# A change to a kernel

A Trainium2 kernel in raw Bass. Each change is traced through the code before it is run; then its result is given, and at the end why.

## The inputs

From the reference program:

~~~python
D_MODEL = 1024
BATCH = 1
SEQ = 128
DEPTH = 1
DEC_BATCH = 1
DEC_SEQ = 2048
PAST_LEN = 256
GRID_W = 64
MIX_POOL = D_MODEL // 2
POOL_WINDOWS = (2, 4, 8, 16)
N_POOL_GROUPS = len(POOL_WINDOWS)
POOL_GROUP_CH = MIX_POOL // N_POOL_GROUPS
SSD_INNER = D_MODEL - MIX_POOL
SSD_HEAD_DIM = 64
SSD_HEADS = SSD_INNER // SSD_HEAD_DIM
SSD_GROUPS = 2
SSD_STATE = 128
CONV_K = 5
CHUNK = 128
CONV_DIM = SSD_INNER + 2 * SSD_GROUPS * SSD_STATE
D_IN_PROJ = MIX_POOL + SSD_INNER + CONV_DIM + 2 * SSD_HEADS
N_EXPERTS = 16
EXPERT_FF = D_MODEL
CAPACITY_FACTOR = 2
N_MOD = 6
POS_BASE = 10000.0
EPS = 1e-6
kernel_name = 'hybrid_pool_ssd_ec_diffusion_step'
~~~

The reference program's inputs, by name, type and shape:

~~~text
x_prompt: float32 [1, 128, 1024]
x_sample: float32 [1, 2048, 1024]
state_ssm_fwd: float32 [1, 1, 8, 64, 128]
state_ssm_bwd: float32 [1, 1, 8, 64, 128]
c: float32 [1, 1024]
c_ctx: float32 [1024]
norm_mix_g: float32 [1, 1024]
w_ada: float32 [1, 1024, 6144]
b_ada: float32 [1, 6144]
w_in: float32 [1, 1024, 2064]
pool_w: float32 [1, 4, 128, 128]
pool_scale: float32 [1, 512]
conv_w: float32 [1, 5, 1024]
conv_b: float32 [1, 1024]
a_log_fwd: float32 [1, 8]
a_log_bwd: float32 [1, 8]
dt_bias_fwd: float32 [1, 8]
dt_bias_bwd: float32 [1, 8]
d_skip: float32 [1, 8]
ssm_norm_g: float32 [1, 512]
w_out: float32 [1, 1024, 1024]
norm_ffn_g: float32 [1, 1024]
w_router: float32 [1, 1024, 16]
w_gate: float32 [1, 16, 1024, 1024]
w_up: float32 [1, 16, 1024, 1024]
w_down: float32 [1, 16, 1024, 1024]
final_norm_g: float32 [1024]
~~~

## The kernel

This version passes the check below. Parts that the changes do not touch are left out, as marked.

~~~python
from contextlib import ExitStack
import numpy as np
import concourse.bass as bass
from concourse import mybir
F32 = mybir.dt.float32
F32R = mybir.dt.float32r
BF16 = mybir.dt.bfloat16
I32 = mybir.dt.int32
U32 = mybir.dt.uint32
ALU = mybir.AluOpType
ACT = mybir.ActivationFunctionType
AX_X = mybir.AxisListType.X
P = 128
D = 1024
KD = D // P
CTX, LAT = 128, 2048
T = CTX + LAT
NT = T // P
# ... lines 19 to 22 left out
HH = 2 * H
NE = 16
CAP_L, CAP_C = 2 * LAT // NE, 2 * CTX // NE
ROWS = CAP_L + CAP_C
# ... lines 27 to 32 left out
C_LAT, C_CTX, G_MIX, G_FFN, G_FIN, G_SSM, S_POOL, B_CONV, W_CONV = 0, 8, 16, 24, 32, 40, 44, 48, 56
NCOL = 96
R_DTB, R_ALOG, R_DSKIP, R_EDGE = 0, 16, 32, 40
NROW = 40 + 64
SH_A, SC_A, G_A, SH_M, SC_M, G_M = (n * KD for n in range(6))
NEG = -1.0e30
def first_tiles(i, n):
    return isinstance(i, int) and i < n
def over_tiles(eng, count, tasks, lead=2):
# ... lines 42 to 61 left out
def hold(eng, settled, *waits):
    regs = [(s, v if isinstance(v, int) else eng.to_reg(v)) for s, v in waits]
    if any(not isinstance(v, int) for _, v in regs):
        eng.wait_ge(settled, 1)
    for s, v in regs:
        eng.wait_ge(s, v)
class Chain:
    def __init__(self, eng, sem):
        self.eng, self.sem = eng, sem
        self.total, self.per, self.last = 0, 0, -1
    def start(self, i):
        if isinstance(i, int):
            self.total += self.per * (i - self.last - 1)
            self.base = self.total
        else:
            self.base = self.total + (i - (self.last + 1)) * self.per
        self.n = 0
    def link(self, ins):
        self.n += 1
        ins.then_inc(self.sem, 1)
        self.eng.wait_ge(self.sem, self.base + self.n)
    def end(self, i):
        if isinstance(i, int):
            self.total += self.n
            self.per, self.last = self.n, i
        else:
            assert self.n == self.per, (self.n, self.per)
class Kit:
# ... lines 90 to 96 left out
    def sem(self, name):
        Kit.used.append(self.dma_sem(name))
        return Kit.used[-1]
# ... lines 100 to 111 left out
def modulation(nc, g, io):
    NB, RING = 12, 4
    with ExitStack() as ctx:
# ... lines 115 to 153 left out
        def _(sp):
            for dst, src in vecs:
                sp.dma_start(dst, src).then_inc(vectors_loaded, 16)
# ... lines 157 to 162 left out
        def _(pool):
            pool.memset(g.ident[:, :], 0.0).then_inc(ones_made, 1)
# ... lines 165 to 184 left out
        def _(pe):
            pe.wait_ge(vectors_loaded, 16 * len(vecs))
            pe.wait_ge(consts_made, 1)
            pe.transpose(ps_cols[:, :], pack[:, :], g.ident[0:NCOL, 0:NCOL]).then_inc(turned, 1)
            pe.transpose(ps_bada[:, :], packb[:, :], g.ident[0:MOD_T, 0:MOD_T]).then_inc(turned, 1)
# ... lines 190 to 199 left out
        def _(dve):
            dve.wait_ge(cols_copied, 3)
            dve.wait_ge(block_done, NB)
            dve.tensor_tensor(g.mod[:, :, :], ps_mod[:, :, :],
                              bada[:, :].unsqueeze(2).broadcast_to([P, MOD_T, 2]), ALU.add).then_inc(mod_chain, 1)
            dve.wait_ge(mod_chain, 1)
            for n, (scale, sc, gain) in enumerate(((g.scale_a, SC_A, G_MIX), (g.scale_m, SC_M, G_FFN))):
                gains = g.cols[:, gain:gain + 8].unsqueeze(2).broadcast_to([P, KD, 2])
                dve.tensor_tensor(scale[:, :, :], g.mod[:, sc:sc + 8, :], gains, ALU.mult).then_inc(mod_chain, 1)
                dve.wait_ge(mod_chain, 2 + 2 * n)
                dve.tensor_tensor(scale[:, :, :], scale[:, :, :], gains, ALU.add).then_inc(mod_chain, 1)
def norm1(nc, g, io, hhi, hlo):
    with ExitStack() as ctx:
# ... lines 213 to 221 left out
        settled = k.sem("settled0")
# ... lines 223 to 240 left out
        def _(sp):
            sp.nop().then_inc(settled, 1)
# ... lines 243 to 256 left out
        def _(pool):
            pool.wait_ge(settled, 1)
# ... lines 259 to 268 left out
        def _(act):
            chain = Chain(act, std_chain)
            def spread(i, b, j):
# ... lines 272 to 278 left out
                act.activation(stat[:, b, 1:2], stat[:, b, 0:1], ACT.Sqrt, bias=g.eps[:, 0:1],
                               scale=1.0 / D).then_inc(std_done, 1)
                chain.end(i)
            def split(i, b, j):
                w = 0 if first_tiles(i, 1) else 1
                act.wait_ge(xt_done, i + 1)
                if not first_tiles(i, 2):
                    act.wait_ge(lo_done, i - 1)
                for kk in range(4):
                    ins = act.activation(ht[:, b, kk, :], ps_t[:, b, kk, :], ACT.Identity,
                                         scale=g.scale_a[:, kk, w:w + 1], bias=g.mod[:, SH_A + kk, w:w + 1])
                ins.then_inc(ht_act, 1)
                act.wait_ge(ht_act, i + 1)
                act.wait_ge(ht_dve, i + 1)
                act.activation(hhi[:, :, tile_cols(i)], ht[:, b, :, :], ACT.Copy).then_inc(hi_done, 1)
# ... lines 294 to 306 left out
        def _(dve):
            dve.wait_ge(pcol_loaded, 32)
            def place(i, b, j):
# ... lines 310 to 314 left out
                dve.tensor_tensor(xin[:, b, 512:D], xin[:, b, 512:D], pcol[:, :], ALU.add).then_inc(pos_added, 1)
            def scale(i, b, j):
# ... lines 317 to 322 left out
            def split(i, b, j):
                w = 0 if first_tiles(i, 1) else 1
                dve.wait_ge(xt_done, i + 1)
                if not first_tiles(i, 2):
                    dve.wait_ge(hi_done, i - 1)
                for kk in range(4, KD):
                    ins = dve.tensor_scalar(ht[:, b, kk, :], ps_t[:, b, kk, :], g.scale_a[:, kk, w:w + 1],
                                            g.mod[:, SH_A + kk, w:w + 1], ALU.mult, ALU.add)
                ins.then_inc(ht_dve, 1)
                dve.wait_ge(hi_done, i + 1)
                dve.tensor_tensor(hlo[:, :, tile_cols(i)], ht[:, b, :, :],
                                  hhi[:, :, tile_cols(i)].bitcast(F32), ALU.subtract).then_inc(lo_done, 1)
# ... lines 335 to 337 left out
def in_projection(nc, g, io, hhi, hlo):
    Z0, P0, NCT = 8, 12, 16
    with ExitStack() as ctx:
# ... lines 341 to 349 left out
        settled = k.sem("settled1")
# ... lines 351 to 372 left out
        def _(sp):
            sp.nop().then_inc(settled, 1)
# ... lines 375 to 391 left out
        def _(pool):
            pool.wait_ge(settled, 1)
# ... lines 394 to 450 left out
        def _(act):
            def split(t, b, j, n=P):
                if isinstance(t, int) and t < 0:
                    act.wait_ge(dtw_loaded, 16)
                else:
                    act.wait_ge(w_loaded[b], j * 16 + 16)
                    if not first_tiles(t, 1):
                        act.wait_ge(macro_done, t * 5)
                act.activation(whi[:, b, :, 0:n], wraw[:, b, :, 0:n], ACT.Copy).then_inc(whi_done, 1)
            def copy_out(t, b, dst, func=ACT.Copy, M=P, ready=()):
                for s, v in ready:
                    act.wait_ge(s, v)
                for m, (_, n, uo) in enumerate(MACROS):
                    act.wait_ge(macro_done, t * 5 + (6 + m))
                    act.activation(dst[0:M, b, uo:uo + n], ps_u[0:M, m, 0:n], func).then_inc(u_done, 1)
# ... lines 466 to 494 left out
            def pool_out(t):
                gi = t - P0
                for m, (_, n, uo) in enumerate(MACROS):
                    act.wait_ge(pmm_done, 5 * gi + m + 1)
                    ins = act.activation(u[:, t % 2, uo:uo + n], ps_p[:, (5 * gi + m) % 2, 0:n], ACT.Copy,
                                         scale=g.cols[:, S_POOL + gi:S_POOL + gi + 1])
# ... lines 501 to 512 left out
        def _(dve):
            chain = Chain(dve, conv_chain)
            def split(t, b, n=P):
                dve.wait_ge(whi_done, t + 2)
                dve.tensor_tensor(wlo[:, b, :, 0:n], wraw[:, b, :, 0:n], whi[:, b, :, 0:n].bitcast(F32),
                                  ALU.subtract).then_inc(wlo_done, 1)
# ... lines 519 to 539 left out
                def link(ins):
                    pool_links[0] += 1
                    ins.then_inc(pool_chain, 1)
                    dve.wait_ge(pool_chain, pool_links[0])
# ... lines 544 to 593 left out
def decays(nc, g, io):
    with ExitStack() as ctx:
# ... lines 596 to 610 left out
        def _(pool):
            pool.memset(g.negf[:, :], 0.0).then_inc(made, 1)
            pool.memset(g.negb[:, :], 0.0).then_inc(made, 1)
            pool.tensor_copy(g.identb[:, :], g.ident[:, :]).then_inc(made, 1)
# ... lines 615 to 620 left out
        def _(act):
# ... lines 622 to 624 left out
            act.activation(e[:, :, :], mag[:, :, :], ACT.Exp, scale=-1.0).then_inc(exp_done, 1)
            for n, (_, dst) in enumerate(rows):
                act.wait_ge(row_done, n + 1)
                act.activation(dst, ps_row[:, n % 2, :], ACT.Copy).then_inc(row_copied, 1)
# ... lines 629 to 646 left out
        def _(dve):
            count = [0]
            def link(ins):
                count[0] += 1
                ins.then_inc(dch, 1)
                dve.wait_ge(dch, count[0])
            bias = g.rows[:, R_DTB:R_DTB + HH].unsqueeze(1).broadcast_to([P, NT, HH])
# ... lines 654 to 677 left out
def back_states(nc, g, io):
    N = NT - 2
    with ExitStack() as ctx:
# ... lines 681 to 687 left out
        ps_x = k.ps("ps_x", [P, 2, 512])
        ps_b = k.ps("ps_b", [P, 2, 512])
        ps_s = k.ps("ps_s", [P, 2, 512])
        settled = k.sem("settled2")
# ... lines 692 to 699 left out
        def _(pool):
            pool.wait_ge(settled, 1)
# ... lines 702 to 712 left out
        def _(sp):
            sp.nop().then_inc(settled, 1)
# ... lines 715 to 723 left out
        def _(pe):
# ... lines 725 to 729 left out
            def turn(n, b, j):
# ... lines 731 to 736 left out
                for a in range(2):
                    ins = pe.transpose(ps_b[:, b, P * a:P * a + P], xb[:, b, 4 + a, :], g.ident[:, :])
# ... lines 739 to 763 left out
        def _(dve):
            chain = Chain(dve, h_chain)
            def weigh(n, b, j):
# ... lines 767 to 770 left out
                dve.tensor_tensor(heads(xw[:, b, :]), heads(ps_x[:, b, :]), per_head(w), ALU.mult).then_inc(xw_done, 1)
            def carry(n, b, j):
# ... lines 773 to 782 left out
                dve.tensor_tensor(hb[:, 1 - b, :], tmp[:, :], ps_s[:, b, :], ALU.add).then_inc(h_done, 1)
                chain.end(n)
            over_tiles(dve, N, [(weigh, 0), (carry, 1)])
def mixer(nc, g, io):
    with ExitStack() as ctx:
# ... lines 788 to 802 left out
        wr = k.sb("wr", [P, KD, NE])
# ... lines 804 to 809 left out
        esm = k.sb("esm", [P, NE])
# ... lines 811 to 815 left out
        S = {}
# ... lines 817 to 833 left out
        def _(sp):
# ... lines 835 to 840 left out
            def load(i, b, j):
                if first_tiles(i, 2):
                    sp.wait_ge(S["wo_lo"], KD)
                else:
                    hold(sp, S["settled3"], (S["mlo_done"], i - 1), (S["ymm_done"], i - 1), (S["resid_done"], i - 1))
# ... lines 846 to 852 left out
        def _(pool):
# ... lines 854 to 861 left out
            def store(i, b, j):
                hold(pool, S["settled3"], (S["resid_done"], i + 1))
                pool.dma_start(io["x2"][tile_cols(i), :], xr[:, b, :]).then_inc(xr_stored[b], 16)
                hold(pool, S["settled3"], (S["xn_done2"], i + 1))
# ... lines 866 to 877 left out
        def _(pe):
            def part_a(i, b, j):
# ... lines 880 to 883 left out
                for a in range(4):
                    pe.transpose(b0[:, P * a:P * a + P], mt[:, b, 8 + a, :], g.ident[:, :])
                    pe.transpose(b1[:, P * a:P * a + P], mt[:, b, 4 + a, :], g.ident[:, :])
                for a in range(2):
                    ins = pe.transpose(b2[:, P * a:P * a + P], mt[:, b, 12 + a, :], g.ident[:, :])
# ... lines 889 to 909 left out
            def part_b(i, b, j):
# ... lines 911 to 941 left out
                if first_tiles(i, 1):
# ... lines 943 to 947 left out
                    for d, src in enumerate((y2, o)):
                        for a in range(4):
                            ins = pe.transpose(b67[:, d, P * a:P * a + P], src[:, P * a:P * a + P], g.ident[:, :])
                    ins.then_inc(S["so_turned"], 1)
            def part_c(i, b, j):
                pe.wait_ge(S["yn_done"], i + 1)
                for a in range(4):
                    ins = pe.transpose(b5[:, P * a:P * a + P], yn[:, P * a:P * a + P], g.ident[:, :])
# ... lines 956 to 969 left out
            def part_d(i, b, j):
# ... lines 971 to 973 left out
                for kk in range(KD):
                    ins = pe.transpose(b34[:, kk // 4, P * (kk % 4):P * (kk % 4) + P], xn[:, b, P * kk:P * kk + P],
                                       g.ident[:, :])
# ... lines 977 to 979 left out
                for kk in range(KD):
                    ins = pe.matmul(b67[:, 0, 0:NE], h2t[:, kk, :], wr[:, kk, :], start=(kk == 0), stop=(kk == KD - 1))
# ... lines 982 to 984 left out
        def _(act):
# ... lines 986 to 989 left out
            def part_a(i, b, j):
# ... lines 991 to 1007 left out
                for q in range(4):
                    act.wait_ge(S["quad_done"], i * 4 + (q + 1))
                    for hh in range(4):
                        c = T_NACUM + 8 * (q // 2) + 4 * (q % 2) + hh
                        ins = act.activation(ex[:, q, P * hh:P * hh + P], b34[:, q % 2, P * hh:P * hh + P], ACT.Exp,
                                             bias=tb[:, b, c:c + 1])
                    ins.then_inc(S["exp_done2"], 1)
            def root(i, s, n, ready, ssq, lnd, r0):
                act.wait_ge(S[ssq], i + 1)
                act.activation(s[:, 1:2], s[:, 0:1], ACT.Ln, bias=g.eps[:, 0:1], scale=1.0 / n).then_inc(S[lnd], 1)
                act.wait_ge(S[lnd], i + 1)
                act.activation(s[:, 2:3], s[:, 1:2], ACT.Exp, scale=-0.5).then_inc(S[r0], 1)
# ... lines 1020 to 1027 left out
            def part_c(i, b, j):
                act.wait_ge(S["yt_done"], i + 1)
                for a in range(4):
                    ins = act.activation(mt[:, b, 4 + a, :], b5[:, P * a:P * a + P], ACT.Copy,
                                         scale=g.cols[:, G_SSM + a:G_SSM + a + 1])
# ... lines 1033 to 1040 left out
            def part_d(i, b, j):
# ... lines 1042 to 1045 left out
                for kk in range(4):
                    ins = act.activation(h2t[:, kk, :], b34[:, 0, P * kk:P * kk + P], ACT.Identity,
                                         scale=g.scale_m[:, kk, w:w + 1], bias=g.mod[:, SH_M + kk, w:w + 1])
                ins.then_inc(S["h2_act"], 1)
                act.wait_ge(S["mx_done"], i + 1)
                act.activation(esm[:, :], b67[:, 0, 0:NE], ACT.Exp, bias=sm[:, 0:1], accum_out=sm[:, 1:2]
# ... lines 1052 to 1054 left out
        def _(dve):
# ... lines 1056 to 1075 left out
            chains = {name: Chain(dve, S[name]) for name in ("hf_chain", "comb_chain", "ynewt", "xnewt", "res_chain")}
            def newton(i, s, n, r0, name):
# ... lines 1078 to 1080 left out
                ch.link(dve.tensor_scalar(s[:, 3:4], s[:, 0:1], 1.0 / n, EPS, ALU.mult, ALU.add))
                ch.link(dve.scalar_tensor_tensor(s[:, 4:5], s[:, 2:3], s[:, 3:4], s[:, 2:3], ALU.mult, ALU.mult))
                ch.link(dve.tensor_scalar(s[:, 5:6], s[:, 4:5], -0.5, 1.5, ALU.mult, ALU.add))
                ch.link(dve.tensor_tensor(s[:, 6:7], s[:, 5:6], s[:, 2:3], ALU.mult))
                ch.end(i)
            def part_b(i, b, j):
# ... lines 1087 to 1093 left out
                else:
# ... lines 1095 to 1099 left out
                    dve.tensor_tensor(g.hf[:, 1 - b, :], y2[:, :], b2[:, :], ALU.add).then_inc(S["hf_done"], 1)
                    ch.end(i - 1)
# ... lines 1102 to 1109 left out
                ch.link(dve.tensor_tensor(y[:, :], y[:, :], y2[:, :], ALU.add))
                ch.link(dve.tensor_tensor(y[:, :], y[:, :], b5[:, :], ALU.add))
                dve.wait_ge(S["xk_done"], i + 1)
                ch.link(dve.tensor_tensor(y[:, :], y[:, :], xk[:, :], ALU.add))
                dve.wait_ge(S["zt_done"], i + 1)
                dve.tensor_tensor(y[:, :], y[:, :], zt[:, b, :], ALU.mult).then_inc(S["comb_done"], 1)
                ch.end(i)
# ... lines 1117 to 1120 left out
            def part_c(i, b, j):
# ... lines 1122 to 1132 left out
                dve.tensor_tensor(xr[:, b, :], o[:, :], xs[:, b, :], ALU.add).then_inc(S["resid_done"], 1)
                ch.end(i)
# ... lines 1135 to 1140 left out
            def part_d(i, b, j):
# ... lines 1142 to 1145 left out
                for kk in range(4, KD):
                    ins = dve.tensor_scalar(h2t[:, kk, :], b34[:, 1, P * (kk - 4):P * (kk - 4) + P],
                                            g.scale_m[:, kk, w:w + 1], g.mod[:, SH_M + kk, w:w + 1], ALU.mult, ALU.add)
# ... lines 1149 to 1152 left out
                dve.tensor_reduce(sm[:, 0:1], b67[:, 0, 0:NE], AX_X, ALU.max, negate=True).then_inc(S["mx_done"], 1)
# ... lines 1154 to 1163 left out
def selection(nc, g, io):
    with ExitStack() as ctx:
        k = Kit(nc, ctx, "selection")
        thr, bit, cand, inc = (k.sb(n, [P, 2, NE], I32) for n in ("thr", "bit", "cand", "inc"))
        cap, keep, cnt, need = (k.sb(n, [P, 2, NE]) for n in ("cap", "keep", "cnt", "need"))
        cmp = k.sb("cmp", [P, NT, NE])
        gt, eq, sel = (k.sb(n, [P, NT, NE], BF16) for n in ("gt", "eq", "sel"))
        le, rank = k.sb("le", [P, NT, NE]), k.sb("rank", [P, NT, NE])
        rest = k.sb("rest", [P, NT, NE])
        tri_b, ones_b = k.sb("tri_b", [P, P], BF16), k.sb("ones_b", [P, P], BF16)
        ps_cnt = k.ps("ps_cnt", [P, 2, NE])
        ps_rank = k.ps("ps_rank", [P, NT, NE])
# ... lines 1176 to 1182 left out
        def _(pool):
            pool.memset(thr[:, :, :], 0).then_inc(made, 1)
            pool.memset(bit[:, :, :], 1 << (BITS - 1)).then_inc(made, 1)
            pool.memset(cap[:, 0, :], float(CAP_C)).then_inc(made, 1)
            pool.memset(cap[:, 1, :], float(CAP_L)).then_inc(made, 1)
            pool.tensor_copy(tri_b[:, :], g.tri_le[:, :]).then_inc(made, 1)
            pool.tensor_copy(ones_b[:, :], g.ones[:, :]).then_inc(made, 1)
            pool.iota(g.slots[:, :], pattern=[[1, CAP_L]], base=0, channel_multiplier=0,
                      allow_small_or_imprecise_dtypes=True).then_inc(made, 1)
            pool.iota(g.vals[:, :, :, 0], pattern=[[1, NT], [0, NE]], base=0, channel_multiplier=0,
                      allow_small_or_imprecise_dtypes=True).then_inc(made, 1)
            pool.iota(g.vals[:, :, :, 1], pattern=[[0, NT], [0, NE]], base=0, channel_multiplier=1,
# ... lines 1195 to 1201 left out
        def _(pe):
            for w in range(2):
                for kk in range(KD):
                    mm = pe.matmul(ps_row[:, w, P * kk:P * kk + P],
                                   g.mod[:, G_M + kk, w:w + 1].broadcast_to([P, P]), g.ident[:, :], start=True, stop=True)
                mm.then_inc(row_done, 1)
            with pe.Fori(0, BITS + 1) as n:
                pe.wait_ge(cnt_done, n + 1)
                pe.matmul(ps_cnt[:, :, :], g.ones[:, :], cnt[:, :, :], start=True, stop=True).then_inc(sum_done, 1)
            for n, flags in enumerate((eq, sel)):
# ... lines 1212 to 1214 left out
                for t in range(1, NT - 1):
                    mm = pe.matmul(ps_rank[:, t + 1:NT, :], ones_b[:, :],
                                   flags[:, t:t + 1, :].broadcast_to([P, NT - 1 - t, NE]), start=False, stop=True,
# ... lines 1218 to 1220 left out
        def _(dve):
            a_ctx, a_lat = two_requests(g.aff)
            def against(dst, values, op):
                d_ctx, d_lat = two_requests(dst)
                dve.tensor_tensor(d_ctx, a_ctx, values[:, 0:1, :], op)
                return dve.tensor_tensor(d_lat, a_lat, values[:, 1:2, :].broadcast_to([P, NT - 1, NE]), op)
            def counted(src):
                dve.tensor_copy(cnt[:, 0:1, :], src[:, 0:1, :])
                dve.tensor_reduce(cnt[:, 1, :], src[:, 1:NT, :].rearrange("p t e -> p e t"), AX_X, ALU.add
# ... lines 1230 to 1232 left out
            with dve.Fori(0, BITS) as n:
                at = n * LINKS
                def link(ins, m):
                    ins.then_inc(chain, 1)
                    dve.wait_ge(chain, at + m)
# ... lines 1238 to 1246 left out
            def link(ins):
                count[0] += 1
                ins.then_inc(chain, 1)
                dve.wait_ge(chain, count[0])
# ... lines 1251 to 1255 left out
            gate = [g.vals[:, :, :, 2 + n] for n in range(3)]
            link(dve.tensor_copy(gate[0], g.aff[:, :, :]))
            link(dve.tensor_tensor(rest[:, :, :], g.aff[:, :, :], gate[0], ALU.subtract))
            link(dve.tensor_copy(gate[1], rest[:, :, :]))
            link(dve.tensor_tensor(rest[:, :, :], rest[:, :, :], gate[1], ALU.subtract))
            dve.tensor_copy(gate[2], rest[:, :, :])
# ... lines 1262 to 1265 left out
            for (dst, src), n in zip(zip(two_requests(le), two_requests(rank)), (1, NT - 1)):
                w = 0 if n == 1 else 1
                ins = dve.tensor_tensor(dst, src, need[:, w:w + 1, :].broadcast_to([P, n, NE]), ALU.is_le)
            link(ins)
            link(dve.tensor_tensor(le[:, :, :], le[:, :, :], eq[:, :, :], ALU.mult))
            dve.tensor_tensor(sel[:, :, :], le[:, :, :], gt[:, :, :], ALU.add).then_inc(flags_done, 1)
            dve.wait_ge(rank_done, 2)
            link(dve.tensor_tensor(rank[:, :, :], ps_rank[:, :, :], sel[:, :, :], ALU.mult))
            link(dve.tensor_scalar(g.pos[:, :, :], rank[:, :, :], -1.0, None, ALU.add))
CH = 256
NCH = 12
RAW, RING = 3, 4
def experts(nc, g, io):
    with ExitStack() as ctx:
# ... lines 1280 to 1282 left out
        xg = k.sb("xg", [P, 3, D])
        xf = k.sb("xf", [P, KD, ROWS])
        xhi, xlo = k.sb("xhi", [P, KD, ROWS], F32R), k.sb("xlo", [P, KD, ROWS], F32R)
        sg, hid = k.sb("sg", [P, 2, ROWS]), k.sb("hid", [P, 2, ROWS])
        hhi, hlo = k.sb("hhi", [P, KD, ROWS], F32R), k.sb("hlo", [P, KD, ROWS], F32R)
        yt = k.sb("yt", [P, KD, ROWS])
        yo = k.sb("yo", [P, 3, D])
        onehot = k.sb("onehot", [P, NT - 1, CAP_L], BF16)
        onehot_c = k.sb("onehot_c", [P, CAP_C], BF16)
        pos_e, val_e = k.sb("pos_e", [P, NT]), k.sb("val_e", [P, NT, NV], BF16)
        got = k.sb("got", [P, 3, 8])
        idx = [k.sb(f"idx{n}", [P, 3], U32) for n in range(3)]
        gate = [k.sb(f"gate{n}", [P, 3]) for n in range(3)]
        ps_r = k.ps("ps_r", [P, 4, 512])
        ps_x = k.ps("ps_x", [P, 2, 512])
        ps_o = k.ps("ps_o", [P, 512])
        ps_i = k.ps("ps_i", [P, 3, 8])
        settled = k.sem("settled")
        w_loaded = k.sems("w_loaded", RAW)
        whi_done, wlo_done = k.sem("whi_done"), k.sem("wlo_done")
        ring_done = k.sem("ring_done")
# ... lines 1304 to 1310 stand in the diff
        outt_done, yo_done = k.sem("outt_done"), k.sem("yo_done")
        added = k.dma_sem("added")
        zeroed = k.sem("zeroed")
        wg = io["w_gate"][0].rearrange("e (k p) f -> e p k f", p=P)
# ... lines 1315 to 1337 stand in the diff
            def gather(e):
                hold(pool, settled, (idx_done, e + 1))
                for a in range(3):
                    n = P if a < 2 else CAP_C
                    pool.indirect_dma_start(xg[0:n, a, :], None, io["normed"],
                                            bass.IndirectOffsetOnAxis(idx[0][0:n, a:a + 1], 0)).then_inc(gathered, 16)
            def scatter(e, a):
                waits = [(yo_done, e * 6 + (2 * a + 2))]
                if not first_tiles(e, 1):
                    waits.append((added, e * 48))
                hold(pool, settled, *waits)
# ... lines 1349 to 1364 stand in the diff
        @block.tensor
        def _(pe):
            def compact(e):
                pe.wait_ge(hot_done, e + 1)
                if not first_tiles(e, 1):
                    pe.wait_ge(idx_done, e)
                for half in range(2):
                    for t in range(NT - 1):
                        pe.matmul(ps_i[:, half, 0:NV], onehot[:, t, P * half:P * half + P], val_e[:, t + 1, :],
# ... lines 1374 to 1392 stand in the diff
                if f == 0:
                    pe.wait_ge(yt_done, e * 8 + 8)
                if not (first_tiles(e, 1) and f == 0):
                    pe.wait_ge(yo_done, e * 6 + f)
# ... lines 1397 to 1411 stand in the diff
                        c = 2 * (ft // 2) + kind
                        bank = (2 * ft + kind) % 4
                        if ft < 2:
                            if not first:
                                pe.wait_ge(yt_done, e * 8 + (2 * ft + kind - 3))
                        else:
                            pe.wait_ge((silu_done, hid_done)[kind], e * 8 + (ft - 1))
                        if ft % 2 == 0:
                            pe.wait_ge(wlo_done, e * NCH + (c + 1))
# ... lines 1421 to 1431 stand in the diff
                    else:
                        pe.wait_ge(yt_done, e * 8 + (dt - 3))
                    if dt == 0 and not first:
# ... lines 1435 to 1444 stand in the diff
            n = c - RING
            base = 0
            if n < 0:
                n, base = n + NCH, -24
            last_tile = 16 + 2 * (n - 8) + 1 if n >= 8 else 4 * (n // 2) + 2 + n % 2
            return e * 24 + (base + last_tile + 1)
        @block.scalar
        def _(act):
            def split(e, c, first):
                if c >= NCH:
                    e, c, first = e + 1, c - NCH, False
                act.wait_ge(w_loaded[c % RAW], e * (16 * NCH // RAW) + (16 * (c // RAW) + 16))
# ... lines 1457 to 1474 stand in the diff
                        act.wait_ge(hid_done, e * 8 + (ft - 1))
                    act.activation(sg[:, ft % 2, :], ps_r[:, (2 * ft) % 4, 0:ROWS], ACT.Silu).then_inc(silu_done, 1)
                    ahead = AHEAD[ft // 2]
                    if ft % 2 < len(ahead):
# ... lines 1479 to 1505 stand in the diff
                dve.wait_ge(whi_done, e * NCH + (c + 1))
                dve.tensor_tensor(wlo[:, c % RING, :, :], raw[:, c % RAW, :, :], whi[:, c % RING, :, :].bitcast(F32),
                                  ALU.subtract).then_inc(wlo_done, 1)
            def one_hot(e):
                hots.start(e)
                if not first_tiles(e, 1):
                    dve.wait_ge(comp_done, e)
                dve.tensor_copy(val_e[:, :, :], g.vals[:, :, bass.ds(e, 1), :].rearrange("p t o v -> p t (o v)"))
                hots.link(dve.tensor_copy(pos_e[:, :], g.pos[:, :, bass.ds(e, 1)].rearrange("p t o -> p (t o)")))
                dve.tensor_scalar(onehot_c[:, :], g.slots[:, 0:CAP_C], pos_e[:, 0:1], None, ALU.is_equal)
                for t in range(NT - 1):
                    ins = dve.tensor_scalar(onehot[:, t, :], g.slots[:, :], pos_e[:, t + 1:t + 2], None, ALU.is_equal)
                ins.then_inc(hot_done, 1)
                hots.end(e)
            def indices(e):
# ... lines 1521 to 1528 stand in the diff
                idxs.link(dve.tensor_tensor(gate[0][:, :], got[:, :, 3], got[:, :, 4], ALU.add))
                dve.tensor_tensor(gate[0][:, :], gate[0][:, :], got[:, :, 2], ALU.add)
# ... lines 1531 to 1543 stand in the diff
            def rows_out(e, f):
                a, half = f // 2, f % 2
                n, w = (P, 1) if a < 2 else (CAP_C, 0)
                cols = slice(512 * half, 512 * half + 512)
# ... lines 1548 to 1569 stand in the diff
                                      ).then_inc(hid_done, 1)
                    dve.wait_ge(hhi_done, e * 8 + (ft + 1))
                    dve.tensor_tensor(hlo[:, ft, :], hid[:, ft % 2, :], hhi[:, ft, :].bitcast(F32), ALU.subtract
# ... lines 1573 to 1601 stand in the diff
    with ExitStack() as ctx:
        k = Kit(nc, ctx, "final")
        xi, xo = k.sb("xi", [P, 2, D]), k.sb("xo", [P, 2, D])
        junk = k.sb("junk", [P, D])
        st = k.sb("st", [P, 2, 4])
        fg = k.sb("fg", [P, D])
        ps_row = k.ps("ps_row", [P, D])
        settled, row_done, fg_done = k.sem("settled"), k.sem("row_done"), k.sem("fg_done")
        x_loaded, stored = k.sems("x_loaded", 2), k.dma_sems("stored", 2)
        ssq_done, std_done, rstd_done, out_done = k.sem("ssq_done"), k.sem("std_done"), k.sem("rstd_done"), k.sem("out_done")
        block = ctx.enter_context(nc.Block())
        @block.sync
        def _(sp):
            sp.nop().then_inc(settled, 1)
            def load(i, b, j):
                if not first_tiles(i, 2):
                    hold(sp, settled, (out_done, i - 1))
# ... lines 1619 to 1621 left out
        def _(pool):
            pool.wait_ge(settled, 1)
            def store(i, b, j):
                hold(pool, settled, (out_done, i + 1))
                dst = io["y_prompt"][0] if first_tiles(i, 1) else io["y_sample"][0][tile_cols(i - 1), :]
                pool.dma_start(dst, xo[:, b, :]).then_inc(stored[b], 16)
# ... lines 1628 to 1631 left out
        def _(pe):
            for kk in range(KD):
                ins = pe.matmul(ps_row[:, P * kk:P * kk + P], g.cols[:, G_FIN + kk:G_FIN + kk + 1].broadcast_to([P, P]),
                                g.ident[:, :], start=True, stop=True)
            ins.then_inc(row_done, 1)
        @block.scalar
        def _(act):
            act.wait_ge(row_done, 1)
            act.activation(fg[:, :], ps_row[:, :], ACT.Copy).then_inc(fg_done, 1)
            def spread(i, b, j):
# ... lines 1642 to 1646 left out
                act.activation(st[:, b, 1:2], st[:, b, 0:1], ACT.Sqrt, bias=g.eps[:, 0:1], scale=1.0 / D).then_inc(std_done, 1)
            over_tiles(act, NT, [(spread, 0)])
        @block.vector
        def _(dve):
            dve.wait_ge(fg_done, 1)
            def scale(i, b, j):
# ... lines 1653 to 1659 left out
            over_tiles(dve, NT, [(scale, 0)])
def build(nc, io):
    Kit.used.clear()
    with ExitStack() as ctx:
# ... lines 1664 to 1667 left out
        g.ident, g.ones = k.sb("ident", [P, P]), k.sb("ones", [P, P])
        g.tri_le, g.tri_ge = k.sb("tri_le", [P, P]), k.sb("tri_ge", [P, P])
        g.cols, g.rows = k.sb("cols", [P, NCOL]), k.sb("rows", [P, NROW])
        g.mod = k.sb("mod", [P, MOD_T, 2])
        g.scale_a, g.scale_m = k.sb("scale_a", [P, KD, 2]), k.sb("scale_m", [P, KD, 2])
# ... lines 1673 to 1675 left out
        with ExitStack() as part:
            kk = Kit(nc, part, "front")
            hhi, hlo = kk.sb("hhi", [P, KD, T], F32R), kk.sb("hlo", [P, KD, T], F32R)
            norm1(nc, g, io, hhi, hlo)
            in_projection(nc, g, io, hhi, hlo)
        give_back(nc)
        g.aff = k.sb("aff", [P, NT, NE])
# ... lines 1683 to 1693 left out
        g.slots = k.sb("slots", [P, CAP_L], BF16)
        g.vals = k.sb("vals", [P, NT, NE, NV], BF16)
        g.pos = k.sb("pos", [P, NT, NE])
# ... lines 1697 to 1716 left out
def kernel(**inputs):
# ... lines 1718 to 1728 left out
    outs = ("y_prompt", "y_sample", "new_fwd", "new_bwd")
    for name, (shape, _) in zip(outs, _OUTS):
# ... lines 1731 to 1733 left out
    return tuple(r.results[0][f"out_{name}"] for name in outs)
~~~

## The check

Each version is built for the chip and then run in the instruction-level simulator with its race detector on. The run must end, and the outputs must be finite and agree with the reference within bounds. A version can fail by a data race, a semaphore race, a deadlock, NaN or inf, wrong values, a read of memory that it has not written, or a refusal by the build. The simulator fills memory that was never written with NaN and refuses most reads of bytes that still belong to an earlier tile.

## Change 1, to the kernel above

~~~diff
--- before.py
+++ after.py
@@ -1304,7 +1304,7 @@
         silu_done, hid_done, hhi_done, hlo_done = k.sem("silu_done"), k.sem("hid_done"), k.sem("hhi_done"), k.sem("hlo_done")
         yt_done = k.sem("yt_done")
         hot_chain, hot_done, comp_done = k.sem("hot_chain"), k.sem("hot_done"), k.sem("comp_done")
-        idx_chain, idx_done, shift_done, out_idx = k.sem("idx_chain"), k.sem("idx_done"), k.sem("shift_done"), k.sem("out_idx")
+        idx_chain, idx_done, out_idx = k.sem("idx_chain"), k.sem("idx_done"), k.sem("out_idx")
         gathered = k.dma_sem("gathered")
         xin_done, xf_act, xf_dve = k.sem("xin_done"), k.sem("xf_act"), k.sem("xf_dve")
         xhi_done, xlo_done = k.sem("xhi_done"), k.sem("xlo_done")
@@ -1315,23 +1315,24 @@
         wu = io["w_up"][0].rearrange("e (k p) f -> e p k f", p=P)
         wd = io["w_down"][0].rearrange("e (k p) f -> e p k f", p=P)
         block = ctx.enter_context(nc.Block())
-        def loops(eng, body):
-            body(0, True, False)
-            with eng.Fori(1, NE - 1) as e:
-                body(e, False, False)
-            body(NE - 1, False, True)
-        AHEAD = [(2, 3), (4, 5), (6, 7), (8,), (9,), (10,), (11,), (12, 13)]
+        def loops(body, eng):
+            body(0, True, 2)
+            with eng.Fori(1, NE - 2) as e:
+                body(e, False, 2)
+            body(NE - 2, False, 1)
+            body(NE - 1, False, 0)
+        AHEAD = [(3,), (4, 5), (6, 7), (8, 9), (10, 11), (12,), (13,), (14,)]
         @block.sync
         def _(sp):
             sp.nop().then_inc(settled, 1)
-            def body(e, first, last):
+            def body(e, first, left):
                 for c in range(NCH):
                     w, col = (wd, c - 8) if c >= 8 else ((wg, wu)[c % 2], c // 2)
                     if not (first and c < RAW):
                         hold(sp, settled, (wlo_done, e * NCH + (c - RAW + 1)))
                     src = w[bass.ds(e, 1), :, :, CH * col:CH * col + CH].rearrange("o p k f -> (o p) k f")
                     sp.dma_start(raw[:, c % RAW, :, :], src).then_inc(w_loaded[c % RAW], 16)
-            loops(sp, body)
+            loops(body, sp)
         @block.gpsimd
         def _(pool):
             pool.wait_ge(settled, 1)
@@ -1349,16 +1350,15 @@
                 n = P if a < 2 else CAP_C
                 pool.indirect_dma_start(io["x2"], bass.IndirectOffsetOnAxis(idx[2][0:n, a:a + 1], 0), yo[0:n, a, :], None,
                                         compute_op=ALU.add).then_inc(added, 16)
-            def body(e, first, last):
+            def body(e, first, left):
                 if not first:
-                    scatter(e - 1, 0)
-                if not last:
-                    gather(e + 1)
-                if not first:
-                    scatter(e - 1, 1)
-                    scatter(e - 1, 2)
+                    for a in range(3):
+                        scatter(e - 1, a)
+                if left > 1:
+                    gather(e + 2)
             gather(0)
-            loops(pool, body)
+            gather(1)
+            loops(body, pool)
             for a in range(3):
                 scatter(NE - 1, a)
             pool.wait_ge(added, 48 * NE)
@@ -1374,19 +1374,16 @@
                                   start=(t == 0), stop=(t == NT - 2))
                 pe.matmul(ps_i[0:CAP_C, 2, 0:NV], onehot_c[:, :], val_e[:, 0, :], start=True, stop=True
                           ).then_inc(comp_done, 1)
-            def rows_in(e):
-                pe.wait_ge(gathered, e * 48 + 48)
-                for kk in range(KD):
-                    if first_tiles(e, 1):
-                        if kk >= 2:
-                            pe.wait_ge((xf_act, xf_dve)[kk % 2], kk // 2)
-                    else:
-                        pe.wait_ge((xf_act, xf_dve)[kk % 2], e * 4 + kk // 2)
-                    for a in range(3):
-                        n = P if a < 2 else CAP_C
-                        ins = pe.transpose(ps_x[:, kk % 2, P * a:P * a + n], xg[0:n, a, P * kk:P * kk + P],
-                                           g.ident[0:n, 0:n])
-                    ins.then_inc(xin_done, 1)
+            def rows_in(e, kk):
+                if kk == 0:
+                    pe.wait_ge(gathered, e * 48 + 48)
+                if not (first_tiles(e, 1) and kk < 2):
+                    pe.wait_ge((xf_act, xf_dve)[kk % 2], e * 4 + kk // 2)
+                for a in range(3):
+                    n = P if a < 2 else CAP_C
+                    ins = pe.transpose(ps_x[:, kk % 2, P * a:P * a + n], xg[0:n, a, P * kk:P * kk + P],
+                                       g.ident[0:n, 0:n])
+                ins.then_inc(xin_done, 1)
             def rows_out(e, f):
                 a, half = f // 2, f % 2
                 n = P if a < 2 else CAP_C
@@ -1397,15 +1394,17 @@
                 for q in range(4):
                     ins = pe.transpose(ps_o[0:n, P * q:P * q + P], yt[:, 4 * half + q, P * a:P * a + n], g.ident[:, :])
                 ins.then_inc(outt_done, 1)
-            def product(dst, c, m, rhi, rlo):
+            def product(dst, c, m, rhi, rlo, hidden_from=None):
                 cols = slice(P * m, P * m + P)
                 for kk in range(KD):
+                    if hidden_from is not None:
+                        pe.wait_ge(hlo_done, hidden_from + (kk + 1))
                     for q, (w, r) in enumerate(((whi, rhi), (whi, rlo), (wlo, rhi))):
                         mm = pe.matmul(dst, w[:, c % RING, kk, cols], r[:, kk, :], start=(kk == 0 and q == 0),
                                        stop=(kk == KD - 1 and q == 2))
                 mm.then_inc(ring_done, 1)
                 return mm
-            def body(e, first, last):
+            def body(e, first, left):
                 pe.wait_ge(xlo_done, e + 1)
                 for ft in range(KD):
                     for kind in range(2):
@@ -1421,11 +1420,8 @@
                         product(ps_r[:, bank, 0:ROWS], c, ft % 2, xhi, xlo)
                     if not first and ft < 6:
                         rows_out(e - 1, ft)
-                    if not last and ft == 2:
-                        compact(e + 1)
-                if not last:
-                    rows_in(e + 1)
-                pe.wait_ge(hlo_done, e * 8 + 8)
+                    if left > 0:
+                        rows_in(e + 1, ft)
                 for dt in range(KD):
                     if dt < 4:
                         pe.wait_ge((silu_done, hid_done)[dt % 2], e * 8 + (7 + dt // 2))
@@ -1435,10 +1431,14 @@
                         pe.wait_ge(outt_done, e * 6)
                     if dt % 2 == 0:
                         pe.wait_ge(wlo_done, e * NCH + (8 + dt // 2 + 1))
-                    product(ps_r[:, dt % 4, 0:ROWS], 8 + dt // 2, dt % 2, hhi, hlo)
+                    product(ps_r[:, dt % 4, 0:ROWS], 8 + dt // 2, dt % 2, hhi, hlo, e * 8 if dt == 0 else None)
+                    if left > 1 and dt == 5:
+                        compact(e + 2)
             compact(0)
-            rows_in(0)
-            loops(pe, body)
+            compact(1)
+            for kk in range(KD):
+                rows_in(0, kk)
+            loops(body, pe)
             for f in range(6):
                 rows_out(NE - 1, f)
         def free_after(e, c):
@@ -1457,18 +1457,17 @@
                 if not (first and c < RING):
                     act.wait_ge(ring_done, free_after(e, c))
                 act.activation(whi[:, c % RING, :, :], raw[:, c % RAW, :, :], ACT.Copy).then_inc(whi_done, 1)
-            def rows_in(e):
-                for kk in range(0, KD, 2):
-                    act.wait_ge(xin_done, e * 8 + (kk + 1))
-                    act.activation(xf[:, kk, 0:CAP_L], ps_x[:, 0, 0:CAP_L], ACT.Identity,
-                                   scale=g.scale_m[:, kk, 1:2], bias=g.mod[:, SH_M + kk, 1:2])
-                    act.activation(xf[:, kk, CAP_L:ROWS], ps_x[:, 0, CAP_L:ROWS], ACT.Identity,
-                                   scale=g.scale_m[:, kk, 0:1], bias=g.mod[:, SH_M + kk, 0:1]).then_inc(xf_act, 1)
+            def rows_in(e, kk):
+                act.wait_ge(xin_done, e * 8 + (kk + 1))
+                act.activation(xf[:, kk, 0:CAP_L], ps_x[:, 0, 0:CAP_L], ACT.Identity,
+                               scale=g.scale_m[:, kk, 1:2], bias=g.mod[:, SH_M + kk, 1:2])
+                act.activation(xf[:, kk, CAP_L:ROWS], ps_x[:, 0, CAP_L:ROWS], ACT.Identity,
+                               scale=g.scale_m[:, kk, 0:1], bias=g.mod[:, SH_M + kk, 0:1]).then_inc(xf_act, 1)
             def rows_high(e):
                 act.wait_ge(xf_act, e * 4 + 4)
                 act.wait_ge(xf_dve, e * 4 + 4)
                 act.activation(xhi[:, :, :], xf[:, :, :], ACT.Copy).then_inc(xhi_done, 1)
-            def body(e, first, last):
+            def body(e, first, left):
                 for ft in range(KD):
                     act.wait_ge(ring_done, e * 24 + (2 * ft + 1))
                     if not (first and ft < 2):
@@ -1479,27 +1478,30 @@
                         split(e, ahead[ft % 2], first)
                     act.wait_ge(hid_done, e * 8 + (ft + 1))
                     act.activation(hhi[:, ft, :], hid[:, ft % 2, :], ACT.Copy).then_inc(hhi_done, 1)
-                if not last:
-                    rows_in(e + 1)
+                    if left > 0 and ft % 2 == 0:
+                        rows_in(e + 1, ft)
                 for dt in range(KD):
                     act.wait_ge(ring_done, e * 24 + (17 + dt))
                     if dt == 0 and not first:
                         act.wait_ge(outt_done, e * 6)
                     act.activation(yt[:, dt, :], ps_r[:, dt % 4, 0:ROWS], ACT.Copy).then_inc(yt_done, 1)
                     ahead = AHEAD[4 + dt // 2]
-                    if dt % 2 < len(ahead) and not (last and ahead[dt % 2] >= NCH):
+                    if dt % 2 < len(ahead) and not (left == 0 and ahead[dt % 2] >= NCH):
                         split(e, ahead[dt % 2], first)
-                    if dt == 2 and not last:
+                    if dt == 2 and left > 0:
                         rows_high(e + 1)
             split(0, 0, True)
             split(0, 1, True)
-            rows_in(0)
+            split(0, 2, True)
+            for kk in range(0, KD, 2):
+                rows_in(0, kk)
             rows_high(0)
-            loops(act, body)
+            loops(body, act)
         @block.vector
         def _(dve):
             hots = Chain(dve, hot_chain)
             idxs = Chain(dve, idx_chain)
+            outs = Chain(dve, out_idx)
             def split(e, c):
                 if c >= NCH:
                     e, c = e + 1, c - NCH
@@ -1521,8 +1523,7 @@
                 idxs.start(e)
                 if not first_tiles(e, 1):
                     dve.wait_ge(gathered, e * 48)
-                    dve.tensor_copy(idx[1][:, :], idx[0][:, :])
-                    dve.tensor_copy(gate[1][:, :], gate[0][:, :]).then_inc(shift_done, 1)
+                    move(1, 0)
                 dve.wait_ge(comp_done, e + 1)
                 dve.tensor_copy(got[:, 0:2, 0:NV], ps_i[:, 0:2, 0:NV])
                 idxs.link(dve.tensor_copy(got[0:CAP_C, 2, 0:NV], ps_i[0:CAP_C, 2, 0:NV]))
@@ -1531,13 +1532,22 @@
                 dve.scalar_tensor_tensor(idx[0][:, :], got[:, :, 0], float(P), got[:, :, 1], ALU.mult, ALU.add
                                          ).then_inc(idx_done, 1)
                 idxs.end(e)
-            def rows_in(e):
-                for kk in range(1, KD, 2):
-                    dve.wait_ge(xin_done, e * 8 + (kk + 1))
-                    dve.tensor_scalar(xf[:, kk, 0:CAP_L], ps_x[:, 1, 0:CAP_L], g.scale_m[:, kk, 1:2],
-                                      g.mod[:, SH_M + kk, 1:2], ALU.mult, ALU.add)
-                    dve.tensor_scalar(xf[:, kk, CAP_L:ROWS], ps_x[:, 1, CAP_L:ROWS], g.scale_m[:, kk, 0:1],
-                                      g.mod[:, SH_M + kk, 0:1], ALU.mult, ALU.add).then_inc(xf_dve, 1)
+            def move(to, frm):
+                dve.tensor_copy(idx[to][:, :], idx[frm][:, :])
+                idxs.link(dve.tensor_copy(gate[to][:, :], gate[frm][:, :]))
+            def take_out(e):
+                outs.start(e)
+                if not first_tiles(e, 1):
+                    dve.wait_ge(added, e * 48)
+                dve.tensor_copy(idx[2][:, :], idx[1][:, :])
+                outs.link(dve.tensor_copy(gate[2][:, :], gate[1][:, :]))
+                outs.end(e)
+            def rows_in(e, kk):
+                dve.wait_ge(xin_done, e * 8 + (kk + 1))
+                dve.tensor_scalar(xf[:, kk, 0:CAP_L], ps_x[:, 1, 0:CAP_L], g.scale_m[:, kk, 1:2],
+                                  g.mod[:, SH_M + kk, 1:2], ALU.mult, ALU.add)
+                dve.tensor_scalar(xf[:, kk, CAP_L:ROWS], ps_x[:, 1, CAP_L:ROWS], g.scale_m[:, kk, 0:1],
+                                  g.mod[:, SH_M + kk, 0:1], ALU.mult, ALU.add).then_inc(xf_dve, 1)
             def rows_low(e):
                 dve.wait_ge(xhi_done, e + 1)
                 dve.tensor_tensor(xlo[:, :, :], xf[:, :, :], xhi[:, :, :].bitcast(F32), ALU.subtract).then_inc(xlo_done, 1)
@@ -1548,22 +1558,11 @@
                 dve.wait_ge(outt_done, e * 6 + (f + 1))
                 dve.scalar_tensor_tensor(yo[0:n, a, cols], ps_o[0:n, :], gate[2][0:n, a:a + 1], g.gm_rows[0:n, w, cols],
                                          ALU.mult, ALU.mult).then_inc(yo_done, 1)
-            def take_out(e):
-                if not first_tiles(e, 1):
-                    dve.wait_ge(added, e * 48)
-                dve.wait_ge(shift_done, e + 1)
-                dve.tensor_copy(idx[2][:, :], idx[1][:, :])
-                dve.tensor_copy(gate[2][:, :], gate[1][:, :]).then_inc(out_idx, 1)
-                dve.wait_ge(out_idx, e + 1)
-            def body(e, first, last):
-                if not first:
-                    take_out(e - 1)
+            def body(e, first, left):
                 for ft in range(KD):
                     ahead = AHEAD[ft // 2]
                     if ft % 2 < len(ahead):
                         split(e, ahead[ft % 2])
-                    if not last and ft == 1:
-                        one_hot(e + 1)
                     dve.wait_ge(ring_done, e * 24 + (2 * ft + 2))
                     dve.wait_ge(silu_done, e * 8 + (ft + 1))
                     dve.tensor_tensor(hid[:, ft % 2, :], sg[:, ft % 2, :], ps_r[:, (2 * ft + 1) % 4, 0:ROWS], ALU.mult
@@ -1573,29 +1572,37 @@
                                       ).then_inc(hlo_done, 1)
                     if not first and ft < 6:
                         rows_out(e - 1, ft)
-                    if not last and ft == 2:
-                        indices(e + 1)
-                if last:
-                    dve.tensor_copy(idx[1][:, :], idx[0][:, :])
-                    dve.tensor_copy(gate[1][:, :], gate[0][:, :]).then_inc(shift_done, 1)
-                else:
-                    rows_in(e + 1)
+                    if left > 0 and ft % 2 == 1:
+                        rows_in(e + 1, ft)
                 for s in range(4, 8):
                     for c in AHEAD[s]:
-                        if not (last and c >= NCH):
+                        if not (left == 0 and c >= NCH):
                             split(e, c)
-                    if s == 5 and not last:
+                    if s == 4:
+                        take_out(e)
+                        if left > 1:
+                            one_hot(e + 2)
+                    if s == 5 and left > 0:
                         rows_low(e + 1)
+                    if s == 6 and left > 1:
+                        indices(e + 2)
+                if left == 1:
+                    idxs.start(NE)
+                    dve.wait_ge(gathered, NE * 48)
+                    move(1, 0)
             dve.memset(got[:, :, :], 0.0).then_inc(zeroed, 1)
             dve.wait_ge(zeroed, 1)
             one_hot(0)
             split(0, 0)
             split(0, 1)
+            split(0, 2)
             indices(0)
-            rows_in(0)
+            one_hot(1)
+            indices(1)
+            for kk in range(1, KD, 2):
+                rows_in(0, kk)
             rows_low(0)
-            loops(dve, body)
-            take_out(NE - 1)
+            loops(body, dve)
             for f in range(6):
                 rows_out(NE - 1, f)
 def final(nc, g, io):
~~~

### Trace

1. The hunks in order.
   - Semaphores: `shift_done` is dropped.
   - `loops`: the argument order changes, `last` becomes `left`, and two trips are peeled at the end. `AHEAD` is re-cut.
   - sync: signature only.
   - gpsimd: all three `scatter(e - 1, a)` go first, then `gather(e + 2)`. The prologue issues `gather(0)` and `gather(1)`. Touches `xg`, `gathered`, `added`, `idx[0]`, `idx[2]`.
   - tensor: `rows_in(e, kk)` is spread over ft, `product` gets `hidden_from` (`hlo_done`), `compact(e + 2)` moves to dt 5, and the prologue runs `compact(0)`, `compact(1)`, `rows_in(0, kk)`. Touches `xg`, `ps_x`, `ps_i`.
   - scalar: `rows_in` is per kk, and `split(0, 2, True)` is added. Touches `xf`, `whi`.
   - vector: `move`, a chained `take_out`, per-kk `rows_in`, `one_hot`/`indices` two experts ahead, and a tail move at `left == 1`.

2. Trips. `body(0, True, 2)`, a loop with e from 1 to 13, then `body(14, False, 1)` and `body(15, False, 0)`. `gather(e + 2)` runs for e = 0..13 and covers 2..15, with 0 and 1 in the prologue. `rows_in(e + 1, ft)` covers 1..15, with 0 in the prologue. `compact`, `one_hot` and `indices` cover 0, 1 and 2..15. No expert is skipped.

3. Do the chain counts survive the extra link in `move`? Let indices(0) have L links. indices(1) has L+1, because `move(1, 0)` links. After it, total = 2L+1, per = L+1, last = 1. indices(2) in body 0 is an integer call and keeps per = L+1, last = 2. In the loop, `self.base = self.total + (i - (self.last + 1)) * self.per` with i = 3 gives the total exactly, and `end` asserts L+1 == L+1. At body 14, `idxs.start(NE)` adds per * (16 - 2 - 1) = 13 trips, for experts 3..15. That matches. `outs` has one link per call. take_out(14) adds 13 for experts 1..13, which also matches.

4. Index rotation. Entering body(0), `idx[0]` holds expert 1 and `idx[1]` expert 0. take_out(0) at s 4 copies 0 into `idx[2]`, then indices(2) at s 6 moves 1 into `idx[1]`. A middle trip behaves alike. At body 14 the tail move puts 15 into `idx[1]`, and take_out(15) reads it. `dve.wait_ge(added, e * 48)` protects `idx[2]` from the earlier scatters, and also `gate[2]`, last read by rows_out(e - 1) at ft 0..5, since those scatters waited for its `yo_done`. Dropping `shift_done` is covered by the link inside `move`.

5. Weight ring with the new `AHEAD`. Chunk 3 at ft 0: `free_after` gives n = 11, base -24, last_tile 23, so e*24, met once the earlier expert is finished. Chunk 4 at ft 2 needs e*24+3, and the scalar engine has waited e*24+5. Chunk 8 at ft 6 needs e*24+11. Chunk 10 at dt 0 needs e*24+15. Chunk 12 at dt 2 needs e*24+18, with 19 already waited. Chunk 14 at dt 6 needs e*24+22, with 23 already waited. Chunks 0..2 are split in the prologue with `first and c < RING`, and RAW = 3 slots hold them. Both split sequences run 3, 4, ..., 14. No cycle here.

6. `xf` and `xhi`. Could rows_in(e + 1) overwrite `xf` while rows_low(e) reads it? The tensor body opens with `pe.wait_ge(xlo_done, e + 1)`, so `xin_done` for e+1 follows that read. rows_high(e + 1) at dt 2 comes after `ring_done` e*24+19, past every gate and up product. Both close.

7. `hidden_from`. At dt 0 the waits are `hlo_done` e*8+1 to e*8+8, one ahead of each kk. Later dt follow them on the same engine. Closed.

8. `xg` is one buffer, `k.sb("xg", [P, 3, D])`. In steady state, does gather(e + 2) wait until rows_in(e + 1) has finished reading? `gather` has one hold: `hold(pool, settled, (idx_done, e + 1))`. For expert e+2 that increment comes from indices(e + 2), behind `dve.wait_ge(comp_done, e + 1)` with its e being e+2. compact(e + 2) runs at dt 5, after all eight rows_in(e + 1, ft). The Trainium skill's tensor engine page states that matmuls start and complete in program order, and a PE transpose is one of them. The last `comp_done` increment therefore follows the transposes. Closed for experts 2..15.

9. The same question for gather(1) in the prologue. The tensor stream is:
   `compact(0)`
   `compact(1)`
   `for kk in range(KD): rows_in(0, kk)`
   Here compact(1) comes before the reads of `xg`, the reverse of step 8. The vector stream is `indices(0)`, `one_hot(1)`, `indices(1)`, and only then rows_in(0, 1).

10. Prologue values by hand. indices(0) raises `idx_done` to 1, and gather(0) issues three DMAs into `xg`, bringing `gathered` to 48. indices(1) waits `gathered` 48 and `comp_done` 2. compact(1) needs `hot_done` 2 and `idx_done` 1, so it does not depend on rows_in(0). Then `idx_done` reaches 2 and gather(1) may write `xg[0:n, a, :]`. Two gathers overlapping in writes is excluded by that 48.

11. Who is reading then? rows_in(0, 0) starts after `gathered` 48 and transposes `xg[0:n, a, 0:128]`. kk 2 needs `xf_act` 1. kk 3 needs `xf_dve` 1, which the vector engine raises in rows_in(0, 1), after its `indices(1)`. Transposes kk 3, 5, 7, and any behind them, therefore necessarily run after `idx_done` = 2 was raised. Nothing makes gather(1) wait for them: its only hold is met by `idx_done` 2, and gather(0)'s completion says nothing about the tensor engine.

12. Is there another edge on the pool queue? Between `gather(0)` and `gather(1)` there is no statement, and `gather` names only `idx_done`. No wait on `xin_done`, `xf_act`, `xf_dve` or `xhi_done` is there. The rows written by gather(1) cover the full width D, so columns 384:512 read by kk 3 and 896:1024 read by kk 7 are included. Every schedule leaves these unordered: a DMA write of `xg` against a tensor engine read of it.

13. Deadlock beforehand? gather(0) depends only on indices(0). indices(1) depends on gather(0) and compact(1). rows_in(0) follows. There is no cycle in the prologue. In body(e), the scatters need `yo_done` from rows_out(e - 1) at ft 0..5, and take_out(e) needs `added` from them afterwards. gather(e + 2) follows indices(e + 2). No cycle either.

14. Semaphore view of `gathered`. The tensor wait for 48 can only be met by gather(0)'s three increments, since gather(1) starts after the 48 was seen. The count is not ambiguous.

15. Weighing. Rotation, chains, ring and steady-state buffer reuse hold. The fault lies in the prologue: expert 1's gather may overwrite `xg` while expert 0's rows are still being transposed out of it. If the simulator let it run, expert 0 could also get expert 1's rows, but the unordered access comes first. Forecast: a data race on `xg` between gather(1) and rows_in(0, kk).

Verdict before the run: it fails with a data race (chance of passing: 4 in 100).

### Result

The version failed with a data race.

~~~text
RaceCondition: Single-core race (core 0)
WRITE(experts_xg) without proper synchronization with prior op READ(experts_xg) which is PE instruction #4977, but this WRITE is only synchronized with PE instructions through #4976. The current op is SDMA packets on SWDGE queue 0 (qPoolDynamic) engines 0,1,2,3,4,5,6,7,8,9,10,11,12,13,14,15 (#104 on engine 0).
Prior Instruction I-6514 :  PE Matmult wait:S[experts_gathered]>=48 out=[dt.float32@experts_ps_x_set:[[1024, 128], [1, 128]]] in=[dt.float32@kept_ident_set:[[128, 128], [1, 128]], dt.float32@experts_xg_set:[[3072, 128], [1, 128]]] start_tensor_calc=True stop_tensor_calc=True is_transpose=True tile_size=(128, 128) tile_position=(0, 0) 
Current Instruction I-6329 :  PL DMACopy out=[dt.float32@experts_xg_set:[[3072, 128], [1, 1024]]] in=[dt.float32@normed_set:[[1024, 2176], [1, 1024]], dt.uint32@experts_idx0_set:[[3, 128], [1, 1]], R[Pool_last_index_6327]] queue=qPoolDynamic mode=Copy oob_is_err=True cce_op=AluOpType.bypass single_packet=False ant_dge_precooked=False  update:S[experts_gathered]+=16
~~~

## Trying a fix

Step 11 found this fault: the WRITE is PL DMACopy I-6329, gather(1) filling `xg`; the READ is PE transpose I-6514, #4977, of rows_in(0, kk). Synchronization through #4976 stops before it. Pool must wait for all eight `xin_done` increments before gather(1).

~~~diff
--- before.py
+++ after.py
@@ -1358,4 +1358,5 @@
                     gather(e + 2)
             gather(0)
+            pool.wait_ge(xin_done, KD)
             gather(1)
             loops(body, pool)
~~~

The eighth `xin_done` increment follows every transpose of expert 0, so gather(1) can no longer overwrite `xg` early. The transposes need gather(0), compact(1) and indices(1), none of which needs gather(1), so no cycle arises. Later `xin_done` increments follow the counted ones on the same engine. Later gathers already follow their reads through `comp_done`. The remaining risk is a fault hidden behind the first message, which is modest since ring, rotation and chains recount cleanly. Chance of passing: 87 in 100.

The patched version passed the check.

The run confirms that ordering `gather(1)` behind expert 0's transposes clears the race, with no deadlock or later fault in the simulator; the patched version was not run on a chip. The patch cures the fault. It gives up only the overlap of `gather(1)` with those reads, which a single `xg` cannot allow, and keeps the rest of the change.

## Why change 1 failed

The deciding rule comes from the code: a buffer's refill must wait for its last reader when that reader is on another engine. `gather` never named that reader; it relied on `idx_done`, which stands for the reads only when something that it waits for comes after them. In the loop that is the compact, which is queued behind them.

In the kernel before the change, `rows_in(0)` preceded `compact(1)` on the tensor queue, so `idx_done` 2 implied that the reads were over. A chip is exposed too: kk 3 waits for `xf_dve` 1, which is issued after `indices(1)`, so expert 1's rows may land first (not run).

The trace in hindsight. Steps 9 to 12 decided it, and they hold: the order of `compact(1)` and `rows_in(0, kk)`, then the single hold of `gather(1)`. Recounted: 13 skipped trips for both `idxs` (experts 3..15) and `outs` (1..13), chunk waits e*24+0, +3, +11, +15, +18 and +22, and `xf_act` 1 and `xf_dve` 1 for kk 2 and 3.

The first result settles that the `xg` read is unordered already at the first transpose, earlier than the kk 3, 5, 7 that step 11 argues from. The patched version settles for the simulator the open doubts on rotation, ring and deadlock. Step 3 leaves the link count L open, and its sum holds for any L; the printed lines of `indices` give L = 2, so `per` is 3 from `indices(1)` on.

To carry over. When the refill of a buffer moves earlier, check that its waits still follow the last read of the old contents, directly or through other engines, in the prologue as well as in the loop.
